# A change to a kernel

A Trainium2 kernel in Tile. Each change is traced through the code before it is run; then its result is given, and at the end why.

## The inputs

From the reference program:

~~~python
D_MODEL = 1024
BATCH = 1
SEQ = 512
DEPTH = 2
CHUNK = 64
N_A_LAYERS = DEPTH // 2
N_B_LAYERS = DEPTH - N_A_LAYERS
A_HEADS = 4
A_DV = D_MODEL // A_HEADS
A_DQK = A_DV // 2
A_QK_W = A_HEADS * A_DQK
A_V_W = A_HEADS * A_DV
A_PROJ = 2 * A_QK_W + 2 * A_V_W + 2 * A_HEADS
B_HEADS = 16
B_DH = D_MODEL // B_HEADS
B_KV_PROJ = 2 * D_MODEL + B_HEADS
Q_BLOCK = 128
D_FF = 4 * D_MODEL
EPS = 1e-6
kernel_name = "yoco_mlstm_fox_adaln_encoder"
_drawn_inputs = setup_inputs
def setup_inputs(seed: int = 0) -> dict:
    key = jax.random.key(seed)
    ks = jax.random.split(key, 17)
    f32 = jnp.float32
    nrm = lambda k, shape: jax.random.normal(k, shape, f32)
    d = D_MODEL
    return {
        "x": nrm(ks[0], (BATCH, SEQ, d)),
        "c": nrm(ks[1], (BATCH, d)),
        "ada_w": nrm(ks[2], (DEPTH, d, 6 * d)) * (0.5 * d ** -0.5),
        "ada_b": nrm(ks[3], (DEPTH, 6 * d)) * 0.02,
        "a_w_in": nrm(ks[4], (N_A_LAYERS, d, A_PROJ)) * d ** -0.5,
        "a_b_i": nrm(ks[5], (N_A_LAYERS, A_HEADS)) * 0.1,
        "a_b_f": jnp.linspace(3.0, 6.0, A_HEADS, dtype=f32)[None, :] + 0.1 * nrm(ks[6], (N_A_LAYERS, A_HEADS)),
        "a_head_gain": 1.0 + 0.02 * nrm(ks[7], (N_A_LAYERS, A_HEADS, A_DV)),
        "a_w_out": nrm(ks[8], (N_A_LAYERS, A_V_W, d)) * A_V_W ** -0.5,
        "kv_gain": 1.0 + 0.02 * nrm(ks[9], (d,)),
        "b_w_kv": nrm(ks[10], (d, B_KV_PROJ)) * d ** -0.5,
        "b_fg_bias": jnp.linspace(1.0, 5.0, B_HEADS, dtype=f32) + 0.1 * nrm(ks[11], (B_HEADS,)),
        "b_w_q": nrm(ks[12], (N_B_LAYERS, d, d)) * d ** -0.5,
        "b_w_out": nrm(ks[13], (N_B_LAYERS, d, d)) * d ** -0.5,
        "mlp_w1": nrm(ks[14], (DEPTH, d, D_FF)) * d ** -0.5,
        "mlp_w2": nrm(ks[15], (DEPTH, D_FF, d)) * D_FF ** -0.5,
        "final_gain": 1.0 + 0.02 * nrm(ks[16], (d,)),
    }
def setup_inputs(seed=0):
    import zlib
    import numpy as np
    out = dict(_drawn_inputs(seed))
    spreads = {}
    factors = {'a_b_i': 8.0, 'a_head_gain': 8.0, 'kv_gain': 8.0, 'final_gain': 2.857}
    for name, (base, spread) in spreads.items():
        noise = np.random.default_rng([zlib.crc32(name.encode()), seed]).standard_normal(out[name].shape)
        drawn = base * np.exp(spread * noise) if base else spread * noise
        out[name] = __import__('jax').numpy.asarray(drawn.astype(out[name].dtype))
    for name, factor in factors.items():
        out[name] = (out[name] * factor).astype(out[name].dtype)
    return out
~~~

## The kernel

This version passes the check below. Parts that the changes do not touch are left out, as marked.

~~~python
from contextlib import ExitStack
import concourse.bass as bass
import concourse.tile as tile
from concourse import mybir
from concourse._compat import with_exitstack
from concourse.masks import make_identity
F32 = mybir.dt.float32
F32R = mybir.dt.float32r
BF16 = mybir.dt.bfloat16
AF = mybir.ActivationFunctionType
ALU = mybir.AluOpType
AX = mybir.AxisListType
P = 128
D = 1024
S = 512
NJ = D // P
NT = S // P
EPS = 1e-6
HA, DQK, DV = 4, 128, 256
HB, DH = 16, 64
QSCALE = DQK ** -0.5
# ... lines 22 to 27 stand in the diff
FULL = slice(0, S)
HALF = [slice(0, 256), slice(256, 512)]
@with_exitstack
def tile_encoder(ctx: ExitStack, tc, x, cols, sel, adaw0, adaw, win, wga, woa, wkv, wgb, wq, wob, w1, w2, out):
    nc = tc.nc
    mm = nc.tensor.matmul
    act = nc.scalar.activation
    dve = nc.vector
    stt = nc.vector.scalar_tensor_tensor
    const = ctx.enter_context(tc.tile_pool(name="const", bufs=1))
    xp = ctx.enter_context(tc.tile_pool(name="xp", bufs=NJ))
    wrp = ctx.enter_context(tc.tile_pool(name="wrp", bufs=4))
    wlp = ctx.enter_context(tc.tile_pool(name="wlp", bufs=5))
    whp = ctx.enter_context(tc.tile_pool(name="whp", bufs=5))
    gp = ctx.enter_context(tc.tile_pool(name="gp", bufs=40))
    sm = ctx.enter_context(tc.tile_pool(name="sm", bufs=16))
    gw = ctx.enter_context(tc.tile_pool(name="gw", bufs=2))
    pp = ctx.enter_context(tc.tile_pool(name="pp", bufs=1, space=bass.MemoryType.PSUM))
    cnt = [0]
    def nm(s):
        cnt[0] += 1
        return f"{s}_{cnt[0]}"
    def slot(dt=F32, n=S, name="g", tag="g"):
        if tag == "g":
            return gp.tile([P, GSLOT], dt, name=nm(name), tag="g")[:, :n]
        return gp.tile([P, S], dt, name=nm(name), tag=tag, bufs=8)[:, :n]
    def temp(name="t"):
        return gp.tile([P, 256], F32, name=nm(name), tag="t", bufs=8)
    def small(n, name="s"):
        return sm.tile([P, 16], F32, name=nm(name), tag="s")[:, :n]
    turn = [0]
    def bank(name, tag):
        return pp.tile([P, S], F32, name=nm(name), tag=tag, bufs={"A": 4, "B": 3, "C": 1}[tag])
    def flip():
        turn[0] ^= 1
        return ("AAAA", "BBBC")[turn[0]]
    nc.scalar.preload_act_table_set("natural_log_exp_and_others")
    col = const.tile([P, N_COLS], F32, name="col")
    nc.sync.dma_start(col, cols)
    xt = [xp.tile([P, S], F32, name=f"x{j}", tag="x") for j in range(NJ)]
    def colv(i, n=1, p0=0, p1=P):
        return col[p0:p1, i:i + n]
    cond = const.tile([P, NJ], F32, name="cond")
    act(cond, colv(C_C, NJ), AF.Exp, scale=-1.0)
# ... lines 72 to 78 stand in the diff
    identb = const.tile([P, P], BF16, name="identb")
    dve.tensor_copy(identb, ident)
    ones_d = const.tile([P, P], F32, name="ones_d")
    nc.gpsimd.memset(ones_d, 1.0 / D)
    ones32 = const.tile([P, 32], F32, name="ones32")
    nc.gpsimd.memset(ones32, 1.0)
    maskb = const.tile([P, P], BF16, name="maskb")
    nc.gpsimd.memset(maskb, 0.0)
    nc.gpsimd.affine_select(maskb, maskb, pattern=[[-1, P]], compare_op=ALU.is_ge, fill=NEG, base=0, channel_multiplier=1)
    eps = const.tile([P, 1], F32, name="eps")
    nc.gpsimd.memset(eps, EPS)
    one = const.tile([P, 1], F32, name="one")
    nc.gpsimd.memset(one, 1.0)
    mod = [const.tile([P, 48], F32, name=f"mod{l}") for l in range(2)]
    omsc = [const.tile([P, 16], F32, name=f"omsc{l}") for l in range(2)]
    def modc(l, v, j):
        return mod[l][:, 8 * v + j:8 * v + j + 1]
    def raw_unit(ap):
        r = wrp.tile([P, 2, S], F32, name=nm("raw"), tag="raw")
        nc.sync.dma_start(r.rearrange("p a b -> p (a b)"), ap)
        return r
    def split(dst_hi, dst_lo, src):
        nc.scalar.copy(dst_hi, src)
        dve.tensor_tensor(dst_lo, src, dst_hi.bitcast(F32), op=ALU.subtract)
    def unit(ap, quiet=False):
        r = raw_unit(ap)
        lo = wlp.tile([P, 2, S], F32R, name=nm("wlo"), tag="wlo")
        hi = whp.tile([P, 2, S], F32R, name=nm("whi"), tag="whi")
        split(hi, lo, r)
# ... lines 108 to 119 stand in the diff
        for kp in range(4):
            u = raw_unit(adaw0[q, kp])
            for kk in range(2):
# ... lines 123 to 177 stand in the diff
            sq = new(name="sq")
            act(sq, xt[j][:, sl], AF.Square)
            if acc is None:
                acc = sq
            else:
                (add or dve).tensor_tensor(acc, acc, sq, op=ALU.add)
        return acc
    def rstd(sl, acc, r=None):
        n = sl.stop - sl.start
        ps = bank("ms", "C")
        mm(ps[:, :n], ones_d, acc, start=True, stop=True)
        r = r if r is not None else (temp if n <= 256 else slot)(name="rstd")
        act(r, ps[:, :n], AF.Ln, bias=eps)
        act(r, r, AF.Exp, scale=-0.5)
        return r
    low = {}
    def squares_low():
        low["acc"] = squares(range(4), FULL, add=nc.gpsimd)
    def rstd_half(i, r=None):
        acc = squares(range(4, 8), HALF[i], low["acc"][:, HALF[i]])
        return rstd(HALF[i], acc, r)
    def modulated(l, vsh, osc, r, sl, hi, lo, js=range(NJ)):
        n = sl.stop - sl.start
        new = temp if n <= 256 else slot
        for j in js:
            w = new(name="w")
            stt(w, xt[j][:, sl], omsc[l][:, osc + j:osc + j + 1], r, op0=ALU.mult, op1=ALU.mult)
# ... lines 205 to 227 stand in the diff
            between()
        if halves:
            sl = HALF[1]
            tg = tag or flip()
            if between:
                for m in range(4):
                    p = bank("ga", tg[m])
                    for k in range(NJ):
                        step(p, k, m, sl)
                    evac(m, p, sl)
            else:
                ps = [bank("ga", tg[m]) for m in range(4)]
                for k in range(NJ):
                    for m in range(4):
# ... lines 242 to 253 stand in the diff
                kk = k % 2
                for t in ts:
                    c = slice(t * P, (t + 1) * P)
                    mm(ps[t], lhi[k][:, c], wl[:, kk], start=k == 0, stop=False)
                    mm(ps[t], llo[k][:, c], wh[:, kk], start=False, stop=False)
                    mm(ps[t], lhi[k][:, c], wh[:, kk], start=False, stop=k == NJ - 1)
            for t in ts:
                evac(t, ps[t])
    def gate_weights(wg, groups):
        G = whp.tile([P, NJ, P], F32R, name=nm("G"), tag="whi")
        nc.gpsimd.memset(G.bitcast(F32), 0.0)
        n = wg.shape[2]
        gr = gw.tile([P, NJ, 16], F32, name=nm("gr"), tag="gr")[:, :, :n]
        nc.sync.dma_start(gr, wg)
        for (c0, c1, o) in groups:
            nc.scalar.copy(G[:, :, o:o + c1 - c0], gr[:, :, c0:c1])
            dve.tensor_tensor(G[:, :, 64 + o:64 + o + c1 - c0], gr[:, :, c0:c1],
                              G[:, :, o:o + c1 - c0].bitcast(F32), op=ALU.subtract)
        return G
    def gates(G, rhi, rlo):
        ps = bank("gate", "B")
        for k in range(NJ):
            mm(ps, G[:, k], rlo[k], start=k == 0, stop=False)
            mm(ps, G[:, k], rhi[k], start=False, stop=k == NJ - 1)
        lo = slot(name="glo")
        nc.scalar.copy(lo[0:64], ps[64:128])
        return ps, lo
    def neg_logf_cumsum(z, n):
        a = slot(name="az")[0:n]
        act(a, z, AF.Abs)
        act(a, a, AF.Exp, scale=-1.0)
        act(a, a, AF.Ln, bias=one[0:n])
        b = slot(name="bz")[0:n]
        act(b, z, AF.Relu, scale=-1.0)
        dve.tensor_tensor(a, a, b, op=ALU.add)
        G = slot(name="G")[0:n]
        on = slot(name="on")[0:n]
# ... lines 291 to 302 stand in the diff
        qh, ql, kh, kl = [], [], [], []
        def ev_q(m, ps, sl):
            qh.append(slot(F32R, name="qh", tag="qt"))
            ql.append(slot(F32R, name="ql", tag="qt"))
            act(qh[m], ps, AF.Copy, scale=QSCALE)
            stt(ql[m], ps, QSCALE, qh[m].bitcast(F32), op0=ALU.mult, op1=ALU.subtract)
        def ev_k(m, ps, sl):
            kh.append(slot(F32R, name="kh", tag="kt"))
            kl.append(slot(F32R, name="kl", tag="kt"))
            split(kh[m], kl[m], ps)
        gemm_a([win[0, i] for i in range(4)], hhi, hlo, ev_q, tag="AAAA", us=uq)
        psg, glo = gates(G0, hhi, hlo)
        zz = slot(name="zz")
        stt(zz[0:64], psg[0:64], colv(C_GA, 1, 0, 64), glo[0:64], op0=ALU.add, op1=ALU.add)
        G, on = neg_logf_cumsum(zz[32:36], 4)
# ... lines 318 to 320 left out
        dve.tensor_tensor(g, zz[0:4], G, op=ALU.add)
        M = slot(name="M")[0:4]
        dve.tensor_tensor_scan(M, on[0:4], g, 0.0, op0=ALU.mult, op1=ALU.max)
        e = slot(name="e")[0:4]
        dve.tensor_tensor(e, G, M, op=ALU.subtract)
# ... lines 326 to 328 left out
        nc.scalar.copy(mr[0:4], M)
        dve.tensor_tensor(mr[32:36], M, mr[0:4].bitcast(F32), op=ALU.subtract)
        tp = bank("gT", "C")
        for t in range(NT):
            nc.tensor.transpose(tp[:, t * 64:(t + 1) * 64], pk[0:64, t * P:(t + 1) * P], ident[0:64, 0:64])
        gc = const.tile([P, NT, 64], F32, name="gc")
        nc.scalar.copy(gc.rearrange("p t c -> p (t c)"), tp[:, :NT * 64])
        gemm_a([win[1, i] for i in range(4)], hhi, hlo, ev_k, tag="AAAA")
        vh, vl, sig = {}, {}, {}
        def ev_v(c):
            def f(t, ps):
                a = slot(F32R, GSLOT, name="vh").rearrange("p (h d) -> p h d", h=2)
                b = slot(F32R, GSLOT, name="vl").rearrange("p (h d) -> p h d", h=2)
                vh[t, c], vl[t, c] = a, b
                split(a[:, :, :DV], b[:, :, :DV], ps.rearrange("p (h d) -> p h d", h=2))
                for dst, val in ((a, 1.0), (b, 0.0)):
                    nc.gpsimd.affine_select(dst[:, :, DV:DV + 2], a[:, :, 0:2].bitcast(F32), pattern=[[0, 2], [0, 2]],
                                            compare_op=ALU.is_gt, fill=val, base=-1, channel_multiplier=0)
            return f
        def ev_o(c):
            def f(t, ps):
                a, s = slot(name="oa"), slot(name="os")
                act(a, ps, AF.Abs)
                dve.tensor_scalar(s, ps, 0.0, None, ALU.min)
                act(a, a, AF.Exp, scale=-1.0)
                act(a, a, AF.Ln, bias=one)
                dve.tensor_tensor(s, s, a, op=ALU.subtract)
                act(s, s, AF.Exp)
                sig[t, c] = s
            return f
        A = {}
        def scores(h):
            mb = bank("mb", "C")
            mm(mb, selr[:, h], mr[0:64], start=True, stop=True)
            for grp in ((0,), (1,), (2, 3)):
                ps = bank("sT", "B")
# ... lines 365 to 367 left out
                for j in grp:
                    n = S - j * P
                    ks = slice(j * P, (j + 1) * P)
                    q = slice(j * P, S)
                    mm(ps[:, o:o + n], kh[h][:, ks], ql[h][:, q], start=True, stop=False)
                    mm(ps[:, o:o + n], kl[h][:, ks], qh[h][:, q], start=False, stop=False)
                    mm(ps[:, o:o + n], kh[h][:, ks], qh[h][:, q], start=False, stop=True)
                    act(W[:, o:o + n], mb[:, q], AF.Exp, bias=gc[:, j, h:h + 1], scale=-1.0)
                    nc.gpsimd.affine_select(W[:, o:o + P], W[:, o:o + P], pattern=[[1, P]],
                                            compare_op=ALU.is_ge, fill=0.0, base=0, channel_multiplier=-1)
                    offs.append((j, o))
                    o += n
                dve.tensor_tensor(W[:, :o], ps[:, :o], W[:, :o], op=ALU.mult)
                ah, al = slot(F32R, name="ah"), slot(F32R, name="al")
                split(ah[:, :o], al[:, :o], W[:, :o])
                for j, oo in offs:
                    A[h, j] = (ah, al, oo)
        def mix(h):
# ... lines 386 to 388 left out
            for i in range(NT):
                ps = bank("num", "B")
                n = DV + 2
                for j in range(i + 1):
                    ah, al, o = A[h, j]
                    b = slice(o + (i - j) * P, o + (i - j + 1) * P)
                    mm(ps[:, :n], ah[:, b], vl[j, c][:, hh], start=j == 0, stop=False)
                    mm(ps[:, :n], al[:, b], vh[j, c][:, hh], start=False, stop=False)
                    mm(ps[:, :n], ah[:, b], vh[j, c][:, hh], start=False, stop=j == i)
                d = slice(hh * DV, (hh + 1) * DV)
                junk = temp(name="junk")
                act(junk, ps[:, :DV], AF.Square, accum_out=sq[:, i:i + 1])
                act(Dn[:, i:i + 1], ps[:, DV:DV + 1], AF.Abs)
                dve.tensor_tensor(sig[i, c][:, d], ps[:, :DV], sig[i, c][:, d], op=ALU.mult)
            dve.tensor_tensor(Dn, Dn, gc[:, :, 32 + h], op=ALU.max)
            dve.reciprocal(Dn, Dn)
            dve.tensor_tensor(sq, sq, Dn, op=ALU.mult)
            dve.tensor_tensor(sq, sq, Dn, op=ALU.mult)
            act(sq, sq, AF.Ln, scale=1.0 / DV, bias=eps)
            act(sq, sq, AF.Exp, scale=-0.5)
            dve.tensor_tensor(sq, sq, Dn, op=ALU.mult)
            for i in range(NT):
                d = slice(hh * DV, (hh + 1) * DV)
                dve.tensor_scalar(sig[i, c][:, d], sig[i, c][:, d], sq[:, i:i + 1], None, ALU.mult)
        yh, yl = [None] * NJ, [None] * NJ
        def ytrans(h):
            for f in range(2 * h, 2 * h + 2):
                ps = bank("yT", "C")
                b = slice((f % 4) * P, (f % 4 + 1) * P)
                for i in range(NT):
                    nc.tensor.transpose(ps[:, i * P:(i + 1) * P], sig[i, h // 2][:, b], ident)
                gn = colv(C_HG + f)
                yh[f], yl[f] = slot(F32R, name="yh", tag="kt"), slot(F32R, name="yl", tag="qt")
                act(yh[f], ps, AF.Copy, scale=gn)
                stt(yl[f], ps, gn, yh[f].bitcast(F32), op0=ALU.mult, op1=ALU.subtract)
        def vg(c):
            gemm_b([win[2 + c, i] for i in range(4)], hhi, hlo, ev_v(c), tag="AAAA", halves=c == 1)
        def og(c):
            gemm_b([win[4 + c, i] for i in range(4)], hhi, hlo, ev_o(c), tag="AAAA")
        vg(0)
        scores(0)
        scores(1)
        og(0)
        mix(0)
        scores(2)
        mix(1)
        scores(3)
        og(1)
        ytrans(0)
        ytrans(1)
        vg(1)
        mix(2)
# ... lines 441 to 456 stand in the diff
        stt(zz[0:16], psg[0:16], colv(C_GB, 1, 0, 16), glo[0:16], op0=ALU.add, op1=ALU.add)
        G, _ = neg_logf_cumsum(zz[0:16], 16)
# ... lines 459 to 465 stand in the diff
                nc.scalar.copy(KF[4 * c + m], ps)
            return f
        hhi, hlo = pairs("h")
        for sl, r in zip(HALF, rs):
            modulated(l, SH1, 0, r, sl, hhi, hlo)
        for c in range(2):
            gemm_a([wkv[c, i] for i in range(4)], khi, klo, ev_k(c))
        def halves(a):
            return slice(64 * a, 64 * a + 64), slice(64 - 64 * a, 128 - 64 * a)
        K2 = [[slot(F32R, name="k2", tag="kt") for _ in range(2)] for _ in range(2)]
        Q2 = [[slot(F32R, name="q2", tag="qt") for _ in range(2)] for _ in range(2)]
        for b in range(2):
            for a in range(2):
# ... lines 479 to 516 stand in the diff
            ts = slice(i * P, n)
            for a in range(2):
                h = 2 * pr + a
                ps = bank("lg", "A")
                mm(ps[:, :n], Q1[h][:, ts], K1[h][:, :n], start=True, stop=False)
                mm(ps[:, :n], Q2[pr % 2][a][:, ts], K2[pr % 2][a][:, :n], start=False, stop=False)
                mm(ps[:, ts], identb, maskb, start=False, stop=True)
                LG[a, i] = ps
        def softmax(pr, i):
            n = (i + 1) * P
            out = []
            for a in range(2):
# ... lines 529 to 535 stand in the diff
                out.append(p)
            return out
        def transposed(pr, i, p):
            n = (i + 1) * P
            for a in range(2):
# ... lines 541 to 547 stand in the diff
                    dve.tensor_copy(t[:, :n], tp[:, :n])
                PT[pr, i, a] = t
        def weighted(pr, i):
            if i == 0:
                OT[pr] = bank("oT", "B")
            oT = OT[pr]
            ts = slice(i * P, (i + 1) * P)
            for j in range(i + 1):
                for a in range(2):
                    h = 2 * pr + a
                    c = (h % 8) * DH
# ... lines 559 to 597 stand in the diff
                r = temp(name="r") if sl.stop - sl.start <= 256 else slot(name="r")
                act(r, ps[:, sl], AF.Relu)
                dve.tensor_tensor(r, r, r, op=ALU.mult)
                split(cu[m][0][:, sl], cu[m][1][:, sl], r)
            for gi in range(2):
                tg = ("kt", "qt")[gi] if c % 2 == 0 else "g"
# ... lines 604 to 612 stand in the diff
                    stt(xt[j][:, sl], ps[:, sl], modc(l, G2, j), xt[j][:, sl], op0=ALU.mult, op1=ALU.add)
                gemm_a([w2[l, c, gi, i] for i in range(4)], uh, ul, ev2, halves=c == 3 and gi == 1, between=between if c == 3 and gi == 1 else None)
                if c == 3 and gi == 0:
                    squares_low()
    def pairs(name):
        return ([slot(F32R, name=name + "h") for _ in range(NJ)], [slot(F32R, name=name + "l") for _ in range(NJ)])
    hhi, hlo = pairs("h")
    uq = []
    for q in range(4):
        ada_first(q)
        if q == 0:
            for j in range(NJ):
                nc.sync.dma_start(xt[j], x[:, j])
            r0 = rstd(FULL, squares(range(NJ), FULL))
# ... lines 627 to 652 stand in the diff
        if i == 0:
            kv.append([slot(F32R, name="kvh", tag="kt") for _ in range(NJ)])
            kv.append([slot(F32R, name="kvl", tag="qt") for _ in range(NJ)])
        sl = HALF[i]
        r = slot(name="rs", n=256)
        rs.append(rstd_half(i, r))
        for j in range(NJ):
# ... lines 660 to 670 stand in the diff
        for jp in range(4):
            w = slot(name="o")
            for e in range(2):
# ... lines 674 to 680 stand in the diff
def _units(w):
    import numpy as np
    k, n = w.shape
    a = w.reshape(k // 256, 2, P, n // S, S).transpose(3, 0, 2, 1, 4)
    return np.ascontiguousarray(a).reshape(n // S, k // 256, P, 2 * S)
def _cols(v):
    import numpy as np
    return np.ascontiguousarray(np.asarray(v).reshape(-1, P).T)
def kernel(x, c, ada_w, ada_b, a_w_in, a_b_i, a_b_f, a_head_gain, a_w_out,
           kv_gain, b_w_kv, b_fg_bias, b_w_q, b_w_out, mlp_w1, mlp_w2, final_gain):
    import numpy as np
# ... lines 692 to 705 left out
    sel = np.zeros((64, HA, P), f32)
    for h in range(HA):
        sel[h, h] = 1.0
        sel[32 + h, h] = 1.0
    def gate_w(w):
        return np.ascontiguousarray(w.reshape(NJ, P, -1).transpose(1, 0, 2))
    arrays = {
        "x": np.ascontiguousarray(x[0].T.reshape(NJ, P, S).transpose(1, 0, 2)),
        "cols": np.ascontiguousarray(cols),
        "sel": sel.reshape(64, HA * P),
        "adaw0": _units(ada_w[0][:, :2048].reshape(D, 2, 4, 256).transpose(0, 2, 1, 3).reshape(D, 2048)),
        "adaw": np.concatenate([_units(ada_w[0][:, 2048:]), _units(ada_w[1])]).reshape(5, 4, 4, P, 2 * S),
        "win": _units(a_w_in[0][:, :3072]),
        "wga": gate_w(a_w_in[0][:, 3072:]),
        "woa": _units(a_w_out[0]),
        "wkv": _units(b_w_kv[:, :2048]),
        "wgb": gate_w(b_w_kv[:, 2048:]),
        "wq": np.ascontiguousarray(b_w_q[0].reshape(NJ, P, NJ, P).transpose(2, 1, 0, 3)).reshape(NJ, P, NJ * P),
        "wob": _units(b_w_out[0]),
        "w1": np.stack([_units(mlp_w1[l]) for l in range(2)]),
        "w2": np.stack([np.stack([_units(mlp_w2[l][1024 * i:1024 * (i + 1)]) for i in range(4)]) for l in range(2)]),
# ... lines 727 to 729 left out
    for name, a in arrays.items():
        feed[f"in_{name}_dram"] = a
        args.append(nc.dram_tensor(f"in_{name}_dram", a.shape, _mybir.dt.from_np(a.dtype), kind="ExternalInput").ap())
    args.append(nc.dram_tensor("out_0_dram", (P, NJ, S), _mybir.dt.float32, kind="ExternalOutput").ap())
# ... lines 734 to 737 left out
    return np.ascontiguousarray(got.transpose(1, 0, 2).reshape(D, S).T).reshape(1, S, D)
~~~

## The check

Each version is built for the chip and then run in the instruction-level simulator with its race detector on. The run must end, and the outputs must be finite and agree with the reference within bounds. A version can fail by a data race, a semaphore race, a deadlock, NaN or inf, wrong values, a read of memory that it has not written, or a refusal by the build. The simulator fills memory that was never written with NaN and refuses most reads of bytes that still belong to an earlier tile. Tile gives a tile its slot at its first write; tiles of one tag take their slots in the order in which the code first writes them, while other ready work may be reordered; a deadlock over slots is found when the kernel is built. The race detector takes semaphore waits and drains, with what follows from them, as order. Queue order serves between TensorE's matmuls and transposes, except in the row-tile case below; on another engine it does not order a compute instruction's write after an earlier compute instruction's read, whatever the distance. It also counts as data races, when nothing orders them, two engines on one PSUM bank and 32-partition quadrant, reads included; two matmuls from different row tiles of one tiling mode into one bank and quadrant; and two Pool instructions in which different Q7 cores both read or both write the same 16 partitions, the cores being counted from each operand's start partition. A wait on an engine's compute instruction covers its earlier compute instructions. Most reads of SBUF or PSUM bytes last written under another tensor's name are refused, padding included.

## Change 1, to the kernel above

~~~diff
--- before.py
+++ after.py
@@ -22,6 +22,9 @@
 KSCALE = DH ** -0.5
 NEG = -1.0e30
 GSLOT = 2 * (DV + 2)
+FILL = [(2, 2, 2, 2)] * 6 + [(0, 1, 1, 1), (1, 1, 1, 0)]
+MID = 4
+RATES = (1.0, 2.4, 1.0)
 C_ADAB, C_HG, C_KV, C_FG, C_C, C_GA, C_GB = 0, 96, 104, 112, 120, 128, 129
 N_COLS = 130
 SH1, SC1, G1, SH2, SC2, G2 = range(6)
@@ -72,7 +75,7 @@
     dve.tensor_scalar(cond, cond, 1.0, None, ALU.add)
     dve.reciprocal(cond, cond)
     dve.tensor_tensor(cond, cond, colv(C_C, NJ), op=ALU.mult)
-    condb = const.tile([P, NJ, 32], F32, name="condb")
+    condb = slot(n=32 * NJ, name="condb").rearrange("p (j o) -> p j o", o=32)
     dve.tensor_copy(condb, cond.rearrange("p (j o) -> p j o", o=1).broadcast_to([P, NJ, 32]))
     ident = const.tile([P, P], F32, name="ident")
     make_identity(nc, ident)
@@ -108,12 +111,14 @@
         if not quiet:
             tick()
         return hi, lo
-    def ada_rows(ps):
-        rows = slot(name="adarow")
-        nc.scalar.copy(rows, ps)
+    def ada_rows(ps, n=P):
+        rows = slot(name="adarow")[0:n]
+        nc.scalar.copy(rows, ps[0:n])
+        return rows
+    def ada_cols(rows, n=P):
         tp = bank("adaT", "C")
         for b in range(4):
-            nc.tensor.transpose(tp[:, b * P:(b + 1) * P], rows[:, b * P:(b + 1) * P], ident)
+            nc.tensor.transpose(tp[:, b * n:(b + 1) * n], rows[:, b * P:(b + 1) * P], ident[0:n, 0:n])
         return tp
     def ada_first(q):
         ps = bank("ada", "C")
@@ -123,55 +128,60 @@
                 k = 2 * kp + kk
                 c = 32 * (k % 4)
                 mm(ps[c:c + 32, :], condb[:, k, :], u[:, kk, :], start=k < 4, stop=k >= 4)
-        tp = ada_rows(ps)
+        tp = ada_cols(ada_rows(ps))
         t = small(4, "adat")
         dve.tensor_reduce(t, tp.rearrange("p (b c) -> p b c", c=P)[:, :, 0:P:32], axis=AX.X, op=ALU.add)
         j = 2 * q
         dve.tensor_tensor(mod[0][:, j:j + 2], t[:, 0:2], colv(C_ADAB + j, 2), op=ALU.add)
         stt(omsc[0][:, j:j + 2], t[:, 2:4], 1.0, colv(C_ADAB + 8 + j, 2), op0=ALU.add, op1=ALU.add)
     fill = []
-    def ada_dve(l, r):
-        acc = {}
-        def step(c, kp):
+    def ada_dve(l, vs):
+        acc, st = {}, {}
+        ng = 2 * len(vs)
+        n = 32 * ng
+        def step(g, kp):
             if kp == 0:
-                acc[c] = slot(name="adaacc")
-            u = raw_unit(adaw[3 * l + r - 1, c, kp])
+                acc[g] = gp.tile([P, S], F32, name=nm("adaacc"), tag="acc", bufs=4)
+            q = 2 * (6 * l + vs[0] - 2) + g
+            u = raw_unit(adaw[q // 4, q % 4, kp])
             for kk in range(2):
                 k = 2 * kp + kk
                 if k == 0:
-                    dve.tensor_scalar(acc[c], u[:, kk], cond[:, k:k + 1], None, ALU.mult)
+                    dve.tensor_scalar(acc[g], u[:, kk], cond[:, k:k + 1], None, ALU.mult)
                 else:
-                    stt(acc[c], u[:, kk], cond[:, k:k + 1], acc[c], op0=ALU.mult, op1=ALU.add)
-            if kp == 3 and c == 3:
-                finish()
+                    stt(acc[g], u[:, kk], cond[:, k:k + 1], acc[g], op0=ALU.mult, op1=ALU.add)
+        def rows():
+            ps = bank("ada", "C")
+            last = mm(ps[n - 32:n, :], ones32, acc[ng - 1], start=True, stop=True)
+            with tc.issue_after(last.ins):
+                for g in range(ng - 1):
+                    mm(ps[32 * g:32 * g + 32, :], ones32, acc[g], start=True, stop=True)
+            st["rows"] = ada_rows(ps, n)
         def finish():
-            ps = bank("ada", "C")
-            last = mm(ps[96:128, :], ones32, acc[3], start=True, stop=True)
-            with tc.issue_after(last.ins):
-                for c in range(3):
-                    mm(ps[32 * c:32 * c + 32, :], ones32, acc[c], start=True, stop=True)
-            tp = ada_rows(ps)
-            o = 16 * r
+            tp = ada_cols(st["rows"], n)
+            o = 8 * vs[0]
             dve.tensor_tensor(
-                mod[l][:, o:o + 16].rearrange("p (c b) -> p c b", b=4),
-                tp.rearrange("p (b q) -> p q b", q=P)[:, 0:P:32, :],
-                colv(C_ADAB + 48 * l + o, 16).rearrange("p (c b) -> p c b", b=4), op=ALU.add)
-            if r == 0:
-                dve.tensor_scalar(omsc[l][:, 0:8], mod[l][:, 8:16], 1.0, None, ALU.add)
-            if r == 2:
-                dve.tensor_scalar(omsc[l][:, 8:16], mod[l][:, 32:40], 1.0, None, ALU.add)
-        for kp in range(4):
-            for c in range(4):
-                fill.append(lambda c=c, kp=kp: step(c, kp))
+                mod[l][:, o:o + 4 * ng].rearrange("p (c b) -> p c b", b=4),
+                tp[:, 0:4 * n].rearrange("p (b q) -> p q b", q=n)[:, 0:n:32, :],
+                colv(C_ADAB + 48 * l + o, 4 * ng).rearrange("p (c b) -> p c b", b=4), op=ALU.add)
+            for v in vs:
+                if v in (SC1, SC2):
+                    o = 8 * (v // 3)
+                    dve.tensor_scalar(omsc[l][:, o:o + 8], mod[l][:, 8 * v:8 * v + 8], 1.0, None, ALU.add)
+        for g in range(ng):
+            for kp in range(4):
+                fill.append((l, vs[0], lambda g=g, kp=kp: step(g, kp)))
+        fill.append((l, vs[0], rows))
+        fill.append((l, vs[0], finish))
     rate = [0.0, 0.0]
     def tick():
         rate[1] += rate[0]
         while rate[1] >= 1.0 and fill:
             rate[1] -= 1.0
-            fill.pop(0)()
-    def drain_fill():
-        while fill:
-            fill.pop(0)()
+            fill.pop(0)[2]()
+    def need(l, v):
+        while fill and fill[0][:2] <= (l, v):
+            fill.pop(0)[2]()
     def squares(js, sl, acc=None, add=None):
         new = temp if sl.stop - sl.start <= 256 else slot
         for j in js:
@@ -205,23 +215,30 @@
             sh = modc(l, vsh, j)
             act(hi[j][:, sl], w, AF.Identity, bias=sh)
             stt(lo[j][:, sl], w, sh, hi[j][:, sl].bitcast(F32), op0=ALU.add, op1=ALU.subtract)
-    def gemm_a(aps, rhi, rlo, evac, halves=False, tag=None, between=None, us=None):
-        us = us or []
+    def prod3(us, ps, k, m, sl, rhi, rlo):
+        wh, wl = us[k // 2]
+        kk = k % 2
+        c = slice(m * P, (m + 1) * P)
+        mm(ps[:, sl], wh[:, kk, c], rlo[k][:, sl], start=k == 0, stop=False)
+        mm(ps[:, sl], wl[:, kk, c], rhi[k][:, sl], start=False, stop=False)
+        mm(ps[:, sl], wh[:, kk, c], rhi[k][:, sl], start=False, stop=k == NJ - 1)
+    def gemm_a(aps, rhi, rlo, evac, halves=False, tag=None, between=None, us=None, mid=None, pre=None):
+        us = us or (pre["us"] if pre else [])
         def step(ps, k, m, sl):
-            wh, wl = us[k // 2]
-            kk = k % 2
-            c = slice(m * P, (m + 1) * P)
-            mm(ps[:, sl], wh[:, kk, c], rlo[k][:, sl], start=k == 0, stop=False)
-            mm(ps[:, sl], wl[:, kk, c], rhi[k][:, sl], start=False, stop=False)
-            mm(ps[:, sl], wh[:, kk, c], rhi[k][:, sl], start=False, stop=k == NJ - 1)
+            prod3(us, ps, k, m, sl, rhi, rlo)
         sl = HALF[0] if halves else FULL
         tg = tag or flip()
-        ps = [bank("ga", tg[m]) for m in range(4)]
+        if mid:
+            tg = tg.replace("C", "A")
+        ps = [pre["ps"] if pre and m == 0 else bank("ga", tg[m]) for m in range(4)]
         for k in range(NJ):
+            if mid and k == MID:
+                mid()
             if len(us) <= k // 2:
                 us.append(unit(aps[k // 2], halves))
             for m in range(4):
-                step(ps[m], k, m, sl)
+                if not (pre and m == 0 and k < pre["k"]):
+                    step(ps[m], k, m, sl)
         for m in range(4):
             evac(m, ps[m], sl)
         if between:
@@ -242,12 +259,16 @@
                         step(ps[m], k, m, sl)
                 for m in range(4):
                     evac(m, ps[m], sl)
-    def gemm_b(aps, lhi, llo, evac, halves=False, tag=None):
+    def gemm_b(aps, lhi, llo, evac, halves=False, tag=None, mid=None):
         tg = tag or flip()
+        if mid:
+            tg = tg.replace("C", "A")
         us = []
         for ts in ((0, 1), (2, 3)) if halves else (range(NT),):
             ps = {t: bank("gb", tg[t]) for t in ts}
             for k in range(NJ):
+                if mid and k == MID and ts[0] == 0:
+                    mid()
                 if len(us) <= k // 2:
                     us.append(unit(aps[k // 2]))
                 wh, wl = us[k // 2]
@@ -291,12 +312,13 @@
         dve.memset(on, 1.0)
         dve.tensor_tensor_scan(G, on, a, 0.0, op0=ALU.mult, op1=ALU.add)
         return G, on
-    def out_proj(l, w, yh, yl, between):
+    def out_proj(l, w, yh, yl, between, pre=None):
         for gi in range(2):
             def ev(m, ps, sl, gi=gi):
                 j = 4 * gi + m
                 stt(xt[j][:, sl], ps[:, sl], modc(l, G1, j), xt[j][:, sl], op0=ALU.mult, op1=ALU.add)
-            gemm_a([w[gi, i] for i in range(4)], yh, yl, ev, halves=gi == 1, between=between if gi == 1 else None)
+            gemm_a([w[gi, i] for i in range(4)], yh, yl, ev, halves=gi == 1, between=between if gi == 1 else None,
+                   pre=None if gi else pre)
             if gi == 0:
                 squares_low()
     def mlstm(l, hhi, hlo, G0, uq, between):
@@ -441,16 +463,16 @@
         mix(3)
         ytrans(2)
         ytrans(3)
-        drain_fill()
+        need(l, G1)
         out_proj(l, woa, yh, yl, between)
-    def fox(l, khi, klo, rs, between):
+    def fox(l, khi, klo, rs, mid, between):
         V = {}
         def ev_v(c):
             def f(t, ps):
                 V[t, c] = slot(name="V")
                 nc.scalar.copy(V[t, c], ps)
             return f
-        gemm_b([wkv[2, i] for i in range(4)], khi, klo, ev_v(0), halves=True)
+        gemm_b([wkv[2, i] for i in range(4)], khi, klo, ev_v(0), halves=True, mid=mid)
         gemm_b([wkv[3, i] for i in range(4)], khi, klo, ev_v(1))
         psg, glo = gates(gate_weights(wgb, [(0, 16, 0)]), khi, klo)
         zz = slot(name="zz")
@@ -459,7 +481,7 @@
         Gh, Gl = slot(F32R, name="Gh"), slot(F32R, name="Gl")
         split(Gh[0:16], Gl[0:16], G)
         oh, ol = [None] * NJ, [None] * NJ
-        OF, KF, K1, Q1 = {}, {}, {}, {}
+        KF, K1, Q1 = {}, {}, {}
         def ev_k(c):
             def f(m, ps, sl):
                 KF[4 * c + m] = slot(name="kf")
@@ -479,38 +501,47 @@
                 oth = halves(a)[1]
                 dve.memset(K2[b][a][oth].bitcast(F32), 0.0)
                 dve.memset(Q2[b][a][oth].bitcast(F32), 1.0)
-        def kprep(pr):
-            for a in range(2):
-                own, oth = halves(a)
-                h = 2 * pr + a
-                k1, k2 = slot(F32R, name="k1", tag="kt"), K2[pr % 2][a]
-                nc.scalar.copy(k1[own], KF[pr][own])
-                nc.sync.dma_start(k1[oth].bitcast(F32), k1[own].bitcast(F32))
-                nc.gpsimd.tensor_tensor(k2[own], KF[pr][own], k1[own].bitcast(F32), op=ALU.subtract)
-                o = oth.start
-                nc.sync.dma_start(k2[o:o + 1].bitcast(F32), Gh[h:h + 1].bitcast(F32))
-                nc.sync.dma_start(k2[o + 1:o + 2].bitcast(F32), Gl[h:h + 1].bitcast(F32))
-                K1[h] = k1
+        def kprep(pr, a):
+            own, oth = halves(a)
+            h = 2 * pr + a
+            k1, k2 = slot(F32R, name="k1", tag="kt"), K2[pr % 2][a]
+            nc.scalar.copy(k1[own], KF[pr][own])
+            nc.sync.dma_start(k1[oth].bitcast(F32), k1[own].bitcast(F32))
+            nc.gpsimd.tensor_tensor(k2[own], KF[pr][own], k1[own].bitcast(F32), op=ALU.subtract)
+            o = oth.start
+            nc.sync.dma_start(k2[o:o + 1].bitcast(F32), Gh[h:h + 1].bitcast(F32))
+            nc.sync.dma_start(k2[o + 1:o + 2].bitcast(F32), Gl[h:h + 1].bitcast(F32))
+            K1[h] = k1
         def qproj(pr):
             st = {}
             def prod(k):
                 if k == 0:
                     st["w"] = [w.rearrange("p a b -> p (a b)").rearrange("p (k m) -> p k m", m=P) for w in unit(wq[pr])]
-                    st["ps"] = bank("q", "C")
+                    st["ps"] = bank("q", "B" if pr == 1 else "C")
                 wh, wl = st["w"]
                 ps = st["ps"]
                 mm(ps, wh[:, k], hlo[k], start=k == 0, stop=False)
                 mm(ps, wl[:, k], hhi[k], start=False, stop=False)
                 mm(ps, wh[:, k], hhi[k], start=False, stop=k == NJ - 1)
                 if k == NJ - 1:
+                    qh, ql = slot(F32R, name="qh"), slot(F32R, name="ql")
+                    act(qh, ps, AF.Copy, scale=KSCALE)
+                    stt(ql, ps, KSCALE, qh.bitcast(F32), op0=ALU.mult, op1=ALU.subtract)
                     for a in range(2):
                         own, oth = halves(a)
                         q1, q2 = slot(F32R, name="q1", tag="qt"), Q2[pr % 2][a]
-                        act(q1[own], ps[own], AF.Copy, scale=KSCALE)
-                        stt(q1[oth], ps[own], KSCALE, q1[own].bitcast(F32), op0=ALU.mult, op1=ALU.subtract)
-                        act(q2[own], ps[own], AF.Copy, scale=KSCALE)
+                        for dst, src in ((q1[own], qh), (q1[oth], ql), (q2[own], qh)):
+                            nc.sync.dma_start(dst.bitcast(F32), src[own].bitcast(F32))
                         Q1[2 * pr + a] = q1
             return [lambda k=k: prod(k) for k in range(NJ)]
+        pre = {"us": []}
+        def outp(k):
+            if k == 0:
+                pre["ps"] = bank("ga", "C")
+            if k % 2 == 0:
+                pre["us"].append(unit(wob[0, k // 2]))
+            prod3(pre["us"], pre["ps"], k, 0, FULL, oh, ol)
+            pre["k"] = k + 1
         LG, PT, OT = {}, {}, {}
         def logits(pr, i):
             n = (i + 1) * P
@@ -529,7 +560,7 @@
                 mx, dn = small(1, "mx"), small(1, "dn")
                 ps = LG[a, i]
                 dve.tensor_reduce(mx, ps[:, :n], axis=AX.X, op=ALU.max, negate=True)
-                p = slot(name="p", n=n)
+                p = temp(name="p")[:, :n] if n <= 256 else slot(name="p", n=n)
                 act(p, ps[:, :n], AF.Exp, bias=mx, accum_out=dn)
                 dve.reciprocal(dn, dn)
                 dve.tensor_scalar(p, p, dn, None, ALU.mult)
@@ -541,7 +572,7 @@
                 tp = bank("pT", "B")
                 for j in range(i + 1):
                     nc.tensor.transpose(tp[:, j * P:(j + 1) * P], p[a][:, j * P:(j + 1) * P], ident)
-                t = slot(name="pt")
+                t = temp(name="pt") if n <= 256 else slot(name="pt")
                 if a:
                     nc.scalar.copy(t[:, :n], tp[:, :n])
                 else:
@@ -559,39 +590,37 @@
                     mm(oT[64 * a:64 * a + 64, ts], V[j, h // 8][:, c:c + DH], PT[pr, i, a][:, j * P:(j + 1) * P],
                        start=j == 0, stop=j == i)
             if i == NT - 1:
-                if pr < 4:
-                    OF[pr] = slot(name="of")
-                    nc.scalar.copy(OF[pr], oT)
-                else:
-                    oh[pr], ol[pr] = slot(F32R, name="oh"), slot(F32R, name="ol")
-                    split(oh[pr], ol[pr], oT)
-        kprep(0)
-        for f in qproj(0):
-            f()
-        kprep(1)
+                oh[pr], ol[pr] = slot(F32R, name="oh"), slot(F32R, name="ol")
+                split(oh[pr], ol[pr], oT)
+        for pr in range(2):
+            for a in range(2):
+                kprep(pr, a)
+        queue = [f for pr in range(NJ) for f in qproj(pr)]
+        for _ in range(NJ):
+            queue.pop(0)()
         steps = [(pr, i) for pr in range(NJ) for i in range(NT)]
-        logits(0, 0)
-        queue = []
+        logits(*steps[0])
+        logits(*steps[1])
+        for _ in range(NJ):
+            queue.pop(0)()
+        queue += [lambda k=k: outp(k) for k in range(6)]
+        ready = softmax(*steps[0])
         for n, (pr, i) in enumerate(steps):
-            if i == 0 and pr + 1 < NJ:
-                queue = qproj(pr + 1)
-            p = softmax(pr, i)
-            for _ in range((3, 3, 2, 0)[i]):
-                if queue:
-                    queue.pop(0)()
+            p = ready
+            if n + 2 < len(steps):
+                logits(*steps[n + 2])
+            transposed(pr, i, p)
             if n + 1 < len(steps):
-                logits(*steps[n + 1])
-            transposed(pr, i, p)
+                ready = softmax(*steps[n + 1])
+            for _ in range(FILL[pr][i]):
+                queue.pop(0)()
             if n:
                 weighted(*steps[n - 1])
-            if i == 1 and pr and pr + 1 < NJ:
-                kprep(pr + 1)
-            if pr == 6 and i < 4:
-                oh[i], ol[i] = slot(F32R, name="oh"), slot(F32R, name="ol")
-                split(oh[i], ol[i], OF[i])
+            if i >= 2 and pr + 2 < NJ:
+                kprep(pr + 2, i - 2)
         weighted(*steps[-1])
-        out_proj(l, wob, oh, ol, between)
-    def mlp(l, hhi, hlo, between):
+        out_proj(l, wob, oh, ol, between, pre)
+    def mlp(l, hhi, hlo, mid, between):
         for c in range(4):
             uh, ul = [], []
             def ev1(m, ps, sl):
@@ -604,9 +633,9 @@
                 cu = [(slot(F32R, name="uh", tag=tg), slot(F32R, name="ul", tag=tg)) for _ in range(4)]
                 uh += [a for a, _ in cu]
                 ul += [b for _, b in cu]
-                if c == 3 and gi == 1:
-                    drain_fill()
-                gemm_a([w1[l, 2 * c + gi, i] for i in range(4)], hhi, hlo, ev1, halves=c == 0 and gi == 0)
+                gemm_a([w1[l, 2 * c + gi, i] for i in range(4)], hhi, hlo, ev1, halves=c == 0 and gi == 0, mid=mid if c == 0 and gi == 0 else None)
+            need(l, G2)
+            rate[0] = RATES[2]
             for gi in range(2):
                 def ev2(m, ps, sl, gi=gi):
                     j = 4 * gi + m
@@ -627,26 +656,24 @@
             G0 = gate_weights(wga, [(0, 4, 0), (4, 8, 32)])
         uq.append(unit(win[0, q]))
         modulated(0, SH1, 0, r0, FULL, hhi, hlo, js=(2 * q, 2 * q + 1))
-    selr = const.tile([64, HA, P], F32R, name="selr")
+    selr = slot(F32R, name="selr")[0:64].rearrange("p (h m) -> p h m", h=HA)
     seld = slot(name="seld")[0:64]
     nc.sync.dma_start(seld, sel)
     nc.scalar.copy(selr.rearrange("p h m -> p (h m)"), seld)
-    ada_dve(0, 1)
-    ada_dve(0, 2)
-    rate[0] = 1.4
+    for l, vs in ((0, (G1, SH2)), (0, (SC2,)), (0, (G2,)), (1, (SH1, SC1)), (1, (G1, SH2)), (1, (SC2, G2))):
+        ada_dve(l, vs)
+    rate[0] = RATES[0]
     def norm2(l):
         t = {}
         def half(i):
             if i == 0:
+                need(l, SC2)
                 t["h"] = pairs("h")
             modulated(l, SH2, 8, rstd_half(i), HALF[i], *t["h"])
         return t, half
     t, half = norm2(0)
     mlstm(0, hhi, hlo, G0, uq, lambda: half(0))
-    half(1)
-    for r in range(3):
-        ada_dve(1, r)
-    rate[0] = 1.0
+    rate[0] = RATES[1]
     rs = []
     kv = []
     def kvnorm(i):
@@ -660,11 +687,10 @@
             w = temp(name="w")
             stt(w, xt[j][:, sl], colv(C_KV + j), r, op0=ALU.mult, op1=ALU.mult)
             split(kv[0][j][:, sl], kv[1][j][:, sl], w)
-    mlp(0, *t["h"], lambda: kvnorm(0))
-    kvnorm(1)
-    t, half = norm2(1)
-    fox(1, *kv, rs, lambda: half(0))
-    half(1)
+    mlp(0, *t["h"], lambda: half(1), lambda: kvnorm(0))
+    need(1, G2)
+    t, half2 = norm2(1)
+    fox(1, *kv, rs, lambda: kvnorm(1), lambda: half2(0))
     rf = []
     def final(i):
         sl = HALF[i]
@@ -674,7 +700,7 @@
                 j = 2 * jp + e
                 stt(w[:, 256 * e:256 * e + 256], xt[j][:, sl], colv(C_FG + j), rf[i], op0=ALU.mult, op1=ALU.mult)
             (nc.sync, nc.scalar)[jp % 2].dma_start(out[:, 2 * jp:2 * jp + 2, sl], w.rearrange("p (e n) -> p e n", e=2))
-    mlp(1, *t["h"], lambda: rf.append(rstd_half(0)))
+    mlp(1, *t["h"], lambda: half2(1), lambda: rf.append(rstd_half(0)))
     rf.append(rstd_half(1))
     final(0)
     final(1)
~~~

### Trace

1. The hunks in order.
- Constants `FILL`, `MID`, `RATES` are added.
- `condb` moves from const to tag g.
- `ada_rows` splits into rows and columns, with a height n.
- `ada_dve` takes a list of vectors and a new tag "acc" (4 slots), and fills in three kinds of item. `need` replaces `drain_fill`.
- `prod3`, `mid` and `pre` enter `gemm_a`; `mid` enters `gemm_b`; `out_proj` takes `pre`.
- fox: `kprep(pr, a)`, q staged in `qh`/`ql` and moved by DMA, bank "q" on B for pair 1, `outp` on bank C, small p and pt in tag t, logits two steps ahead, `OF` removed.
- mlp: `mid`, `need`, `rate`. `selr` goes to tag g. The half(1) and kvnorm(1) calls become `mid`.

2. Space. The pools in bytes: xp 16384, raw 16384, wlo 20480, whi 20480, g 40 x 2064 = 82560, kt and qt 32768, t 8192, acc 8192, sm 1024, gw 1024, in all 207488. Visible const tiles are about 3840. That is 211328, and 211968 if g tiles pad to 2080. The Trainium skill's SBUF page leaves about 208 KiB = 212992 usable. It fits by about 1 KiB on printed lines; the left-out lines 318-320, 326-328, 365-367 and 386-388 could add a const tile, but nothing shows one.

3. Ada indices. q = 2*(6l + v0 - 2) + g gives 0-3, 4-5, 6-7, 8-11, 12-15, 16-19, which is exactly 5 x 4 units. For ng = 2, n = 64: the matmuls write ps[32:64] and ps[0:32], the copy reads ps[0:64], and the transposes fill tp[:, 0:256]. The view with q = 64 and step 32 gives 2 x 4, matching `mod` columns 4*ng = 8. Nothing unwritten is read. The quadrants differ, so each `start=True` clears only its own bits.

4. Are modulation values present before use? Items: group 1 is 1-18, then 19-28, 29-38, 39-56, 57-74, 75-92. mlstm ticks 20 times at 1.0 (k, v0, o0, o1, v1), so 1-20 run and `G1` is ready. out_proj gi=0 runs 21-24, and `need(0, SC2)` runs 25-28 before half(0). mlp(0) c=0 gi=1 adds 4 x 2.4, nine items, 29-37; `need(0, G2)` runs 38. Then 52 ticks at 1.0 run 39-90, and `need(1, G2)` runs 91 and 92. All precede their readers.

5. Can `rows` close a slot cycle? `rows` needs bank C and then a g slot; in a "BBBC" gemm after k=0, C is held until evac(3). If that gemm's `evac` wrote a g tile first, the tag order would close a cycle. Flip parity: flip 1 gives BBBC and even flips give AAAA. out_proj uses 1-3. mlp(0) uses 4,5 / 6 / 7,8, then 9-12, 13-16, 17-21. Item 17 falls in v1 (AAAA), 27 in `need`, 37 in flip 6 (AAAA), 55 at k=0 of flip 11, before C is first written there. Item 73 falls at k=4 of flip 15 (BBBC), but that is a w2 gemm whose `ev2` writes only `xt`. So C is released without a g slot. Item 74 takes only C.

6. Does "acc" block raw slots? After item 73 the next accumulator write is item 75, in the following gemm, so no raw tile is stuck ahead of the units at k=6. At item 55 the rows finish before item 57 needs a slot. Four slots suffice.

7. `mid`. mlp(0)'s first gemm is flip 4, AAAA, reading columns 0:256 while half(1) writes 256:512 at k=4; "ms" takes the free C. mlp(1) starts at flip 29, BBBC, turned into BBBA by the replace. fox's first gemm_b is flip 22; its first pass covers t = 0, 1 and kvnorm(1) writes columns 256:512 before the pass with t = 2, 3. `rs` has both entries before `zip(HALF, rs)`. The name `half` is not rebound, since the later one is `half2`.

8. `pre`. `FILL` sums to 6 x 8 + 3 + 3 = 54 = 48 qproj items + 6 outp items. outp(0) runs at (6,1), and outp 3, 4, 5 at (7,0), (7,1), (7,2). oh[5] is written by weighted(5,3) at (6,0), so all reads follow. In `gemm_a`, len(us) is 3, and unit 3 is appended at k=6; m=0 skips k 0-5. Would m=3 want C while `pre["ps"]` holds it? fox's flips are 22, 23, 24, 25, so out_proj gi=0 is flip 26, AAAA. No second C bank is asked for. q(7) leaves C at (5,3), and `fill` is empty.

9. Attention buffers. Tag A holds logits n and n+1; logits(n+2) follows softmax(n), which is the last reader of its two slots. K2[pr%2] is rewritten from (pr,2), after logits(pr,3) was issued at (pr,1); Q2 is rewritten at (pr,3). K2 takes 4 kt slots and K1 takes 4; K1 of pr is released by logits(pr,3). qt is alike.

10. Partition moves. q1[oth] gets ql[own], and q1[own] and q2[own] get qh[own], by DMA, the same values as before. q2[oth] keeps its 1.0. All bytes of `qh` and `ql` are written first, and DMA touches only SBUF.

11. Tags t and g. At (pr,0) and (pr,1) there are at most p 2+2 and pt 2+2, which is 8. For g at (3,3): h 16, KF 3, V 8, Gh/Gl 2, oh/ol 6 is 35, plus p 2, pt(3,2) 2, pt(3,3) 2, above 40 by one. Is that a deadlock? p is released by transposes into PSUM, and pt(3,2) by weighted(3,2), which needs no new g slot. The release does not depend on the waiting write, so it only delays. For oh[3]: 34 + 2 + pt 2 + q staging 2 = 40.

12. `condb` and `selr` in g: every byte read is written under their own tiles, all 256 columns and 64 x 512. They are released after ada_first(3) and scores(3), and the accumulators have left g, so mlstm's demand falls.

13. Forecast: no fault is expected. The riskiest new access is bank C held by `pre["ps"]` through out_proj, closed by flip 26 giving "AAAA". What remains is the thin space margin and slot pressure in g.

Verdict before the run: it passes the check (chance of passing: 80 in 100).

### Result

The version passed the check.

## Why change 1 passed

A near version deadlocked:

~~~text
DeadlockException: Deadlock detected!
Tile whi_1758_8630 (needed by I-8631, InstTensorCopy from kernel.py::105) is waiting for a slot of tag 'whi' of pool 'whp' (bufs=5); all of that tag's slots are held by whi_1735_8456, whi_1738_8486, whi_1741_8516, whi_1744_8546, whi_1755_8600.
Tile raw_1772_8755 (needed by I-8756, InstDMACopy from kernel.py::102) is waiting for a slot of tag 'raw' of pool 'wrp' (bufs=4); all of that tag's slots are held by raw_1756_8627, raw_1759_8657, raw_1762_8687, raw_1769_8725.
Tile ms_1699_8240 (needed by I-8241, InstMatmult from kernel.py::205) is waiting for a slot of tag 'C' of pool 'pp' (bufs=1); all of that tag's slots are held by ga_1694_8155.
[cut]
~~~

From that version to this one (the hunks that bear on the fault; 14 others are left out):

~~~diff
--- before.py
+++ after.py
@@ -24,6 +24,5 @@
 GSLOT = 2 * (DV + 2)
 FILL = [(2, 2, 2, 2)] * 6 + [(0, 1, 1, 1), (1, 1, 1, 0)]
-EARLY = (["g"] * 4, ["g"] * 4, ["g", "g", "qt", "qt"])
-MID = 6
+MID = 4
 RATES = (1.0, 2.4, 1.0)
 C_ADAB, C_HG, C_KV, C_FG, C_C, C_GA, C_GB = 0, 96, 104, 112, 120, 128, 129
@@ -234,4 +229,6 @@
         sl = HALF[0] if halves else FULL
         tg = tag or flip()
+        if mid:
+            tg = tg.replace("C", "A")
         ps = [pre["ps"] if pre and m == 0 else bank("ga", tg[m]) for m in range(4)]
         for k in range(NJ):
@@ -639,6 +634,5 @@
                 uh += [a for a, _ in cu]
                 ul += [b for _, b in cu]
-                gemm_a([w1[l, 2 * c + gi, i] for i in range(4)], hhi, hlo, ev1, halves=c == 0 and gi == 0, mid=mid if c == 0 and gi == 0 else None,
-                       us=u1 if c == 0 and gi == 0 else None)
+                gemm_a([w1[l, 2 * c + gi, i] for i in range(4)], hhi, hlo, ev1, halves=c == 0 and gi == 0, mid=mid if c == 0 and gi == 0 else None)
             need(l, G2)
             rate[0] = RATES[2]
@@ -711,5 +701,5 @@
                 stt(w[:, 256 * e:256 * e + 256], xt[j][:, sl], colv(C_FG + j), rf[i], op0=ALU.mult, op1=ALU.mult)
             (nc.sync, nc.scalar)[jp % 2].dma_start(out[:, 2 * jp:2 * jp + 2, sl], w.rearrange("p (e n) -> p e n", e=2))
-    mlp(1, *t["h"], lambda: half2(1), list(ue), lambda: rf.append(rstd_half(0)))
+    mlp(1, *t["h"], lambda: half2(1), lambda: rf.append(rstd_half(0)))
     rf.append(rstd_half(1))
     final(0)
~~~

The easiest place to break is `mid` in mlp(1)'s first gemm. By parity that gemm draws "BBBC", so its fourth `ga` bank would take the only C bank. `half2(1)` then needs C for `ms`. Its rstd and eight `w` temps of tag t come before the `r` temps that `ev1` writes, since the evacuations follow `mid`. C is released only by `evac(3)`, whose `r` queues behind temps that need `ms`: a cycle. `tg = tg.replace("C", "A")` under `if mid:` gives "BBBA" and leaves C free.

The near version lacks that line. Its message has `ms_1699_8240` waiting for tag C, held by `ga_1694_8155`. Four names lie between them, the four `sq` temps; no unit was built there because `us=u1` supplied them. Counting on through the printed allocations lands on `whi_1735_8456` as the first unit of the next w1 gemm, so the site is mlp(1)'s first gemm. The `whi` and `raw` waits are the backlog. `MID` (6 or 4) does not matter: both precede the evacuations. The rule comes from the stated slot order plus the code; that the cycle closes through tag t is inferred, as that part of the message is cut.

On a chip. No chip run of this version is shown, and a pass in the simulator leaves that open.

The trace in hindsight. Recounted and agreeing: 211328 bytes, items 1 to 92, flips 22, 26 and 29, 54 fill items, 41 and 40 g slots. Step 7 decided the case with "turned into BBBA by the replace", but did not say what that prevents. Step 5 had the mechanism, a C bank whose `evac` first needs a slot queued behind the waiter, and rightly excused item 73 since `ev2` writes only `xt`; it was not applied to `ms` and tag t. Step 13 ranked `pre["ps"]` as riskiest, while the near run failed at `ms`. Step 2 rested partly on left-out lines; the pass settles its thin margin and step 11's g pressure.

To carry over. When a callback is moved into the middle of a gemm, check whether its PSUM tag has a single bank that the gemm holds, and whether the evacuation freeing that bank first needs a slot queued behind the callback's own tiles.
